# A change to a kernel

A Trainium2 kernel in raw Bass. Each change is traced through the code before it is run; then its result is given, and at the end why.

## The inputs

From the reference program:

~~~python
D_MODEL = 1024
BATCH = 1
SEQ = 1024
DEPTH = 1
DEC_BATCH = 8
DEC_SEQ = 16
PAST_LEN = 512
CHUNK = 64
SB_HEADS = 8
SB_HEAD_DIM = 64
SB_WIDTH = SB_HEADS * SB_HEAD_DIM
SB_Q_BLOCK = 128
HG_HEADS = 4
HG_KEY_DIM = 128
HG_VAL_DIM = 128
HG_KEY_WIDTH = HG_HEADS * HG_KEY_DIM
HG_VAL_WIDTH = HG_HEADS * HG_VAL_DIM
HG_BLOCK = 16
NORM_EPS = 1e-6
IN_SIZES = (SB_WIDTH, SB_WIDTH, SB_WIDTH, SB_WIDTH,
            HG_KEY_WIDTH, HG_KEY_WIDTH, HG_VAL_WIDTH, HG_VAL_WIDTH,
            D_MODEL, D_MODEL)
IN_WIDTH = sum(IN_SIZES)
kernel_name = 'stickbreak_hgrn2_streaming_step'
_drawn_inputs = setup_inputs
def setup_inputs(seed: int = 0) -> dict:
    key = jax.random.key(seed)
    ks = jax.random.split(key, 16)
    f32 = jnp.float32
    nrm = lambda k, shape: jax.random.normal(k, shape, f32)
    return {
        'x_prompt': nrm(ks[0], (BATCH, SEQ, D_MODEL)),
        'x_sample': nrm(ks[1], (DEC_BATCH, DEC_SEQ, D_MODEL)),
        'cache_sb_k': nrm(ks[2], (DEPTH, DEC_BATCH, PAST_LEN, SB_HEADS, SB_HEAD_DIM)),
        'cache_sb_v': nrm(ks[3], (DEPTH, DEC_BATCH, PAST_LEN, SB_HEADS, SB_HEAD_DIM)),
        'state_hgrn': 0.5 * nrm(ks[4], (DEPTH, DEC_BATCH, HG_HEADS, HG_KEY_DIM, HG_VAL_DIM)),
        'g_pre': 1.0 + 0.02 * nrm(ks[5], (DEPTH, D_MODEL)),
        'w_in': nrm(ks[6], (DEPTH, D_MODEL, IN_WIDTH)) * D_MODEL ** -0.5,
        'b_gate': 0.02 * nrm(ks[7], (DEPTH, 2 * D_MODEL)),
        'hg_lb_raw': 0.1 * nrm(ks[8], (DEPTH + 1, HG_KEY_WIDTH)),
        'hg_norm_g': 1.0 + 0.02 * nrm(ks[9], (DEPTH, HG_HEADS, HG_VAL_DIM)),
        'w_branch_a': nrm(ks[10], (DEPTH, SB_WIDTH, D_MODEL)) * SB_WIDTH ** -0.5,
        'w_branch_b': nrm(ks[11], (DEPTH, HG_VAL_WIDTH, D_MODEL)) * HG_VAL_WIDTH ** -0.5,
        'w_out': nrm(ks[12], (DEPTH, D_MODEL, D_MODEL)) * D_MODEL ** -0.5,
        'g_post': 1.0 + 0.02 * nrm(ks[13], (DEPTH, D_MODEL)),
    }
def setup_inputs(seed=0):
    import zlib
    import numpy as np
    out = dict(_drawn_inputs(seed))
    spreads = {}
    factors = {}
    for name, (base, spread) in spreads.items():
        noise = np.random.default_rng([zlib.crc32(name.encode()), seed]).standard_normal(out[name].shape)
        drawn = base * np.exp(spread * noise) if base else spread * noise
        out[name] = jnp.asarray(drawn.astype(out[name].dtype))
    for name, factor in factors.items():
        out[name] = (out[name] * factor).astype(out[name].dtype)
    return out
~~~

## The kernel

This version passes the check below. Parts that the changes do not touch are left out, as marked.

~~~python
from contextlib import ExitStack
import numpy as np
import concourse.bass as bass
from concourse import mybir
F32 = mybir.dt.float32
F32R = mybir.dt.float32r
ALU = mybir.AluOpType
ACT = mybir.ActivationFunctionType
P = 128
D = 1024
SEQ, STREAMS, DSEQ, PAST = 1024, 8, 16, 512
TOK = SEQ + STREAMS * DSEQ
# ... lines 13 to 16 left out
DH = 64
QW = 512
NS = 24
PIECES = 3
EPS = 1e-6
BIG = 3.0e38
# ... lines 23 to 50 left out
def spread(weights, total):
    out, acc, done = [], 0.0, 0
    for w in weights:
        acc += w
        upto = int(round(total * acc / sum(weights)))
# ... lines 56 to 58 left out
B_STEPS = NS + 3
B_PIECES = spread([700 if n < 2 else max(QW - first_col(n), 300) if n < NS else 400 for n in range(B_STEPS)], 12 * PIECES)
# ... lines 61 to 84 left out
def output_product(n):
    return divmod(n, 3) if n < 18 else (6 + n % 2, (n - 18) // 2)
def tile_rank(n):
    wd, j, _ = STEPS[n]
    return 4 * wd + 3 - j
def rows_until(n):
    return sum(tile_rank(i) > 0 for i in range(n + 1))
# ... lines 92 to 97 stand in the diff
STACK_STEPS = (9, 10, 11)
RELOAD_STEPS = (7, 9, 11)
def build(nc, xT, wch, ckT, cv, st, c1, c2, yT, okT, ov, osp, oss, spill):
    with ExitStack() as ctx:
# ... lines 102 to 114 left out
        def over(offset):
            o = [offset]
            def place(name, shape, dt=F32):
                t = at(name, shape, dt, o[0])
                o[0] += 4 * int(np.prod(shape[1:]))
                return t
            return place
        def sem(name):
            return ctx.enter_context(nc.semaphore(name))
# ... lines 124 to 147 left out
        KT_, kt_o = take("KTc", [P, STREAMS, PAST])
        V_, v_o = take("Vc", [P, STREAMS, 4, P])
# ... lines 150 to 152 left out
        qbd, _ = take("qbd", [P, STREAMS, 2, DSEQ])
        kTs, _ = take("kTs", [P, P])
        vs, _ = take("vs", [P, P])
        zAs, _ = take("zAs", [P, P])
        tmpT = [take(f"tmpT{i}", [P, WIN])[0] for i in range(2)]
        negtri_r, _ = take("negtri_r", [P, P], F32R)
        negones_r, _ = take("negones_r", [P, P], F32R)
        bm, _ = take("bm", [P, NBLK + STREAMS])
        be, _ = take("be", [P, NBLK + STREAMS])
        gg, _ = take("gg", [P, NBLK + STREAMS])
        em, _ = take("em", [P, STREAMS])
        bt_o = off[0]
# ... lines 165 to 167 left out
        SUM = [take(f"SUM{h}", [P, QW])[0] for h in range(2)]
        SUH = [take(f"SUH{h}", [P, QW], F32R)[0] for h in range(2)]
        SUL = [take(f"SUL{h}", [P, QW], F32R)[0] for h in range(2)]
        aw_o = off[0]
# ... lines 172 to 187 stand in the diff
        oc_s = place("oc_s", [P, P])
        hsq_s = place("hsq_s", [P, P])
        imaskH = place("imaskH", [P, 8, P], F32R)
        S0s = place("S0s", [P, STREAMS, P])
        oc = place("oc", [P, 4 * P])
        place = over(bt_o)
        imaskL = place("imaskL", [P, 8, P], F32R)
        kendL = [place(f"kendL{i}", [P, P], F32R) for i in range(2)]
        place = over(aw_o)
        hsq = place("hsq", [P, 4 * P])
        hrs = place("hrs", [P, 4 * P])
        place = over(work + 4 * (KT_N + 7) * TOK)
        attm = [place(f"attm{i}", [P, P]) for i in range(3)]
        OC, HSQ, HRS = (oc, oc, oc_s), (hsq, hsq, hsq_s), (hrs, hrs, hrs_s)
        place = over(kt_o)
        xw = [place(f"xw{w}", [P, KT_N, WIN]) for w in range(2)]
        xsq = [place(f"xsq{i}", [P, 2, WIN]) for i in range(2)]
        place = over(bt_o)
# ... lines 206 to 209 left out
        place = over(work)
# ... lines 211 to 213 left out
        place = over(work)
# ... lines 215 to 217 left out
        bank = [ctx.enter_context(nc.psum_tensor(f"bank{i}", [P, 512], F32)) for i in range(8)]
        CH, Z, OB, TB, XB = bank[0:2], bank[2:5], bank[5], bank[6], bank[7]
        OH = (OB, XB)
# ... lines 221 to 224 left out
        ident = cst(C1, k1, "ident")
        bgate, lbraw, hgn, gpre, gpost, eps_col = (cst(C1, k1, n) for n in ("bgate", "lbraw", "hgn", "gpre", "gpost", "eps"))
        negtri, negones, causal, hgmask, hgmask_s, smask, reset, reset_s, rows4, rows8 = (
# ... lines 228 to 268 left out
        s_a = sem("weights")
        s_am = sem("weights_masked")
        s_av = sem("values_added")
# ... lines 272 to 277 left out
        s_spA = sem("gated_a_spilled")
        s_spB = sem("gated_b_spilled")
        s_zs = sem("sample_scores")
        s_Es = sem("sample_exp")
# ... lines 282 to 295 stand in the diff
        s_bmc = sem("block_ends_copied")
        s_A = sem("decay_centred")
        s_ge = sem("block_decay_log")
# ... lines 299 to 303 left out
        s_S0l = sem("state_loaded")
        s_S0m = sem("state_scaled")
# ... lines 306 to 461 left out
        def _(pe):
            def product(g, w, q, n=None):
# ... lines 464 to 469 left out
                for m in range(8 * q, 8 * q + 8):
# ... lines 471 to 478 left out
                    weights = wl[g % 3] if part == 2 else wh[g % 2]
                    rows = xl if part == 1 else xh
# ... lines 481 to 514 left out
            for p in range(PAIRS):
# ... lines 516 to 519 left out
                for n in range(B_STEPS):
# ... lines 521 to 535 left out
                    if 2 <= n <= NS + 1:
# ... lines 537 to 539 left out
                        def add(weights, rows, lo):
                            return nc.tensor.matmul(Z[m % 3][:, lo:QW], weights, rows[:, lo:QW], start=False, stop=True,
                                                    skip_group_check=True)
# ... lines 543 to 546 left out
                        else:
# ... lines 548 to 550 left out
                            if q == 1:
                                pe.wait_ge(s_S, SUMS * p + sums_until(m - 2))
                                add(negones, SUM[h], cs)
                            else:
                                pe.wait_ge(s_Sh, SUM_SPLITS * p + sum_rows_until(m))
                                add(negones_r[:, :], SUH[h], cs)
                                pe.wait_ge(s_Sl, SUM_SPLITS * p + sum_rows_until(m))
                                add(negones_r[:, :], SUL[h], cs)
                            pe.wait_ge(s_spl, SPLITS * p + rows_until(m))
                            i = add(negtri_r[:, :], SPL[m % 2], c0)
# ... lines 561 to 563 left out
                    if n >= 3:
                        m = n - 3
                        wd, j, h = STEPS[m]
                        c0, t = first_col(m), NS * p + m
# ... lines 568 to 579 left out
                        nc.tensor.matmul(OH[h][:, c0:QW], v_nat[:, j * P:(j + 1) * P], Aw[m % 2][:, c0:QW],
                                         start=(j == 4 * wd + 3), stop=(j == 0), skip_group_check=True).then_inc(s_av, 1)
# ... lines 582 to 585 left out
                    turn_recurrence(p, w12)
                late = []
                for m in range(A_STEPS):
                    if m == 0:
# ... lines 590 to 634 stand in the diff
                        before, between, after = {7: (pieces[:mid], [], pieces[mid:]), NT: ([], pieces, [])}.get(
                            c, ([], pieces[:mid], pieces[mid:]))
                        for x in before:
                            product(8 + 8 * p + x // 9, x // 3 % 3, x % 3)
                        if c < NT:
                            pe.wait_ge(s_hke, 2 * (p + 1))
                            need(pe, s_kn, NT * p + c)
                            need(pe, s_knl, NT * p + c)
                            if c >= 7:
                                pe.wait_ge(s_hl, 3 * p + 1)
# ... lines 645 to 652 stand in the diff
                        for x in between:
                            product(8 + 8 * p + x // 9, x // 3 % 3, x % 3)
                        if 1 <= c <= NT:
                            b = c - 1
# ... lines 657 to 660 left out
                            if b < 8:
                                if b >= 2:
                                    pe.wait_ge(s_ch, NBLK * p + 4 * (b - 1))
                                updates = ((Z[b % 2], b % 2),)
                            else:
                                pe.wait_ge(s_ch, NBLK * (p + 1))
                                updates = ((Z[0], 0), (Z[1], 1))
                            for bk, slot in updates:
                                blocks = slice(4 * slot, 4 * slot + 4)
                                for i, (keys, values) in enumerate(((kendH, imaskH), (kendH, imaskL), (kendL, imaskH))):
                                    mm = nc.tensor.matmul(bk[:, :], keys[b % 2][:, :],
# ... lines 672 to 676 left out
                        if 2 <= c <= NT + 1:
# ... lines 678 to 685 left out
                            nc.tensor.matmul(OB[:, o0:o0 + P], i_nat[:, b * P:(b + 1) * P], attm[b % 3][:, :],
                                             start=True, stop=True)
                            if b < 8:
                                for s in range(4):
# ... lines 690 to 692 left out
                                    i = nc.tensor.matmul(OB[:, o0 + BLK * s:o0 + BLK * s + BLK], St[nb % 8][:, :],
                                                         hq[:, nb * BLK:(nb + 1) * BLK], start=False, stop=True,
                                                         skip_group_check=True)
                            else:
                                pe.wait_ge(s_S0m, p + 1)
                                for s in range(STREAMS):
                                    i = nc.tensor.matmul(OB[:, o0 + DSEQ * s:o0 + DSEQ * s + DSEQ], S0s[:, s, :],
                                                         hq[:, SEQ + DSEQ * s:SEQ + DSEQ * s + DSEQ], start=False, stop=True,
                                                         skip_group_check=True)
# ... lines 702 to 721 left out
            for g in range(GATE_G0 + 4, OUT_G0):
# ... lines 723 to 732 left out
                for w in range(NW):
# ... lines 734 to 736 left out
                    for half, bk in ((0, UA[n % 2]), (1, UB[n % 2])):
                        for m in range(12):
# ... lines 739 to 742 left out
                            weights = wl[g % 3] if part == 2 else wh[g % 2]
                            rows = gl if part == 1 else gh
# ... lines 745 to 768 left out
        def _(act):
# ... lines 770 to 774 left out
            def tmp_free(idx):
# ... lines 776 to 778 left out
                half, r = divmod(r, 6)
# ... lines 780 to 807 left out
            def high_parts(pp, what):
# ... lines 809 to 816 left out
                for h in range(2):
                    own, other = slice(DH * h, DH * h + DH), slice(DH * (1 - h), DH * (1 - h) + DH)
# ... lines 819 to 869 left out
            def gated_high(t):
                act.wait_ge(s_gr[t], 16)
                nc.scalar.activation(gh[:, ROW_OF[t], :], graw[:, ROW_OF[t], :], ACT.Copy).then_inc(s_gh, 1)
# ... lines 873 to 885 left out
            nc.scalar.activation(lbv[:, 1:3, :], lbv[:, 1:3, :], ACT.Exp).then_inc(s_lbe, 1)
            act.wait_ge(s_lb, 6)
            nc.scalar.activation(lbv[:, 4, :], lbv[:, 4, :], ACT.Ln).then_inc(s_lbe, 1)
            for w in range(NW):
                act.wait_ge(s_xms, w + 1)
                need(act, s_xn, KT_N * w)
                nc.scalar.activation(xrs[:, :], Z[w][:, 0:WIN], ACT.Ln, scale=-1.0 / D, bias=eps_col).then_inc(s_xln, 1)
                act.wait_ge(s_xln, w + 1)
                nc.scalar.activation(xrs[:, :], xrs[:, :], ACT.Exp, scale=-0.5).then_inc(s_xrs, 1)
# ... lines 895 to 897 left out
                for r in range(4):
                    act.wait_ge(s_xn, KT_N * w + 2 * r + 2)
                    nc.scalar.activation(xh[:, 2 * r:2 * r + 2, w * WIN:(w + 1) * WIN], xw[w][:, 2 * r:2 * r + 2, :],
                                         ACT.Copy).then_inc(s_xhi, 1)
# ... lines 902 to 914 left out
            for p in range(PAIRS):
                recurrence_over(act, p - 1, norm=False)
                late = []
                for n in range(B_STEPS):
                    if n < NS:
                        c0, t = first_col(n), NS * p + n
# ... lines 921 to 923 left out
                        nc.scalar.activation(E[n % 3][:, c0:QW], Z[n % 3][:, c0:QW], ACT.Exp).then_inc(s_E, 1)
                        act.wait_ge(s_E, t + 1)
                        nc.scalar.activation(E[n % 3][:, c0:QW], E[n % 3][:, c0:QW], ACT.Ln, bias=1.0).then_inc(s_L, 1)
                    if 2 <= n <= NS + 1:
                        m = n - 2
                        c0, t = first_col(m), NS * p + m
                        act.wait_ge(s_cum, t + 1)
                        need(act, s_av, t - 1)
                        if m < 2:
                            need(act, s_hg, 3 * p)
                        nc.scalar.activation(Aw[m % 2][:, c0:QW], Z[m % 3][:, c0:QW], ACT.Exp).then_inc(s_a, 1)
# ... lines 935 to 938 left out
                    for w12 in ended(B_PIECES[n]):
                        window_recurrence(p, w12)
                        late.append(divmod(w12, 3))
# ... lines 942 to 965 stand in the diff
                            act.wait_ge(s_kt, NT * p + c + 1)
                            need(act, s_KV, NT * p + c - 1 if c >= 2 else 0)
                            nc.scalar.activation(kendH[c % 2][:, :], XB[:, 0:P], ACT.Copy).then_inc(s_kn, 1)
                        for g in range(3):
                            if c == MS_STEP[g]:
# ... lines 971 to 975 left out
                                nc.scalar.activation(HRS[g][:, 0:n], HRS[g][:, 0:n], ACT.Exp, scale=-0.5).then_inc(s_hr, 1)
                        if c in OUT_STEP:
# ... lines 978 to 981 left out
                            nc.scalar.activation(OC[g][:, 0:n], OB[:, 0:n], ACT.Copy).then_inc(s_oc, 1)
# ... lines 983 to 1009 left out
            for dm in range(7):
                act.wait_ge(s_mg, 3 * dm + 3)
                nc.scalar.activation(xh[:, dm, :], slots[dm][:, :], ACT.Copy).then_inc(s_mh, 1)
            for w in range(NW):
                cols = slice(w * WIN, (w + 1) * WIN)
                act.wait_ge(s_mg, 21 + w + 1)
                nc.scalar.activation(xh[:, 7, cols], slots[7][:, cols], ACT.Copy).then_inc(s_mh, 1)
            def y_rstd(w):
                act.wait_ge(s_yn, w + 1)
                nc.scalar.activation(yrs[w][:, :], Z[w][:, 0:WIN], ACT.Ln, scale=-1.0 / D, bias=eps_col).then_inc(s_yl, 1)
                act.wait_ge(s_yl, w + 1)
                nc.scalar.activation(yrs[w][:, :], yrs[w][:, :], ACT.Exp, scale=-0.5).then_inc(s_yr, 1)
# ... lines 1022 to 1034 left out
        def _(dve):
            V = nc.vector
            def split_weights(g):
# ... lines 1038 to 1041 left out
                V.tensor_tensor(wl[g % 3][:, :, :], wr[g % 3][:, :, :], wh[g % 2][:, :, :].bitcast(F32),
                                ALU.subtract).then_inc(s_wlo, 1)
# ... lines 1044 to 1052 left out
            def low_parts(pp, what):
                dve.wait_ge(s_qkh, 6 * pp + (2, 6)[what])
                if what == 0:
                    for h in range(2):
                        own, other = slice(DH * h, DH * h + DH), slice(DH * (1 - h), DH * (1 - h) + DH)
# ... lines 1058 to 1061 left out
                for n, (h, dst) in enumerate(((1, 1), (1, 0), (0, 1), (0, 0))):
                    own, to = slice(DH * h, DH * h + DH), slice(DH * dst, DH * dst + DH)
# ... lines 1064 to 1078 left out
            def values_low(p, c):
                dve.wait_ge(s_im, NT * p + c + 1)
                blocks, rows, b0 = (4, rows4, 4 * (c % 2)) if c < 8 else (8, rows8, 0)
# ... lines 1082 to 1109 left out
            for w in range(NW):
# ... lines 1111 to 1115 left out
                for k in range(KT_N):
                    V.scalar_tensor_tensor(xw[w][:, k, :], xw[w][:, k, :], gpre[:, k:k + 1], xrs[:, 0:WIN],
                                           ALU.mult, ALU.mult).then_inc(s_xn, 1)
# ... lines 1119 to 1131 left out
            for p in range(PAIRS):
                recurrence_over(dve, p - 1, norm=False)
                late = []
                for n in range(B_STEPS):
                    if n < NS:
# ... lines 1137 to 1140 left out
                        if diagonal(n):
                            i.then_inc(s_sp1, 1)
                            dve.wait_ge(s_sp1, DIAGS * p + diagonals_until(n))
                            V.tensor_tensor(e[:, c0:c0 + P], e[:, c0:c0 + P], causal, ALU.mult).then_inc(s_sp, 1)
                        else:
                            i.then_inc(s_sp, 1)
                        if q > 0:
# ... lines 1148 to 1151 left out
                            V.tensor_tensor(SPL[n % 2][:, c0:QW], e[:, c0:QW], SPH[n % 2][:, c0:QW].bitcast(F32),
                                            ALU.subtract).then_inc(s_spl, 1)
                        if q > 1:
# ... lines 1155 to 1158 left out
                            V.tensor_tensor(SUL[h][:, cs:QW], SUM[h][:, cs:QW], SUH[h][:, cs:QW].bitcast(F32),
                                            ALU.subtract).then_inc(s_Sl, 1)
                    if n >= 3:
                        wd, j, h = STEPS[n - 3]
                        if j == 0 and h == 1:
                            dve.wait_ge(s_silu, 6 * p + 3)
                            dve.wait_ge(s_av, NS * p + n - 2)
                            for g in range(2):
                                r = slice(DH * g, DH * g + DH)
                                i = V.tensor_tensor(zA[r, wd * QW:(wd + 1) * QW], OH[g][r, :], zA[r, wd * QW:(wd + 1) * QW],
                                                    ALU.mult)
                            i.then_inc(s_gA, 1)
                    if n == 12:
# ... lines 1172 to 1174 left out
                        need(dve, s_zs, 3 * p)
# ... lines 1176 to 1178 left out
                        for h in range(2):
                            r = slice(DH * h, DH * h + DH)
                            V.tensor_copy(qbd[r, :, h, :], qT[r, SEQ:TOK].rearrange("d (i t) -> d i t", t=DSEQ)).then_inc(s_cp, 1)
                        V.tensor_copy(kTs[:, :], kT[:, SEQ:TOK]).then_inc(s_cp, 1)
                        V.tensor_copy(vs[:, :], v_nat[:, SEQ:TOK]).then_inc(s_cp, 1)
# ... lines 1184 to 1193 left out
                for m in range(A_STEPS):
                    if m == 0:
                        dve.wait_ge(s_lf, 3 * (p + 1))
                        for c in range(NT):
# ... lines 1198 to 1203 stand in the diff
                        V.tensor_copy(bm[:, 0:NBLK], bp[:, :, BLK // 2 - 1]).then_inc(s_bmc, 1)
                        V.tensor_copy(bm[:, NBLK:], bs[:, :, DSEQ // 2 - 1]).then_inc(s_bmc, 1)
                        V.tensor_copy(be[:, 0:NBLK], bp[:, :, BLK - 1]).then_inc(s_bmc, 1)
                        V.tensor_copy(be[:, NBLK:], bs[:, :, DSEQ - 1]).then_inc(s_bmc, 1)
                        dve.wait_ge(s_bmc, 4 * (p + 1))
                        V.tensor_tensor(bp, bp, bm[:, 0:NBLK, None].broadcast_to([P, NBLK, BLK]), ALU.subtract).then_inc(s_A, 1)
                        V.tensor_tensor(bs, bs, bm[:, NBLK:, None].broadcast_to([P, STREAMS, DSEQ]), ALU.subtract).then_inc(s_A, 1)
                        V.tensor_tensor(be[:, :], be[:, :], bm[:, :], ALU.subtract).then_inc(s_ge, 1)
                        dve.wait_ge(s_ge, 2 * p + 1)
                        V.tensor_tensor(be[:, 0:NBLK - 1], be[:, 0:NBLK - 1], bm[:, 1:NBLK], ALU.add).then_inc(s_ge, 1)
# ... lines 1214 to 1240 stand in the diff
                        V.tensor_tensor(lf[:, 0:SEQ].rearrange("c (n t) -> c n t", t=BLK), kb[:, 0:SEQ].rearrange("c (n t) -> c n t", t=BLK),
                                        gg[:, 0:NBLK, None].broadcast_to([P, NBLK, BLK]), ALU.mult).then_inc(s_hke, 1)
                        V.tensor_tensor(lf[:, SEQ:TOK].rearrange("c (n t) -> c n t", t=DSEQ), kb[:, SEQ:TOK].rearrange("c (n t) -> c n t", t=DSEQ),
# ... lines 1244 to 1257 stand in the diff
                            dve.wait_ge(s_at, NT * p + c + 1)
                            if c >= 3:
                                dve.wait_ge(s_h3, NT * p + c - 2)
                            V.scalar_tensor_tensor(attm[c % 3][:, :], Z[2][:, 0:P], BIG, hgmask if c < 8 else hgmask_s,
                                                   ALU.min, ALU.mult).then_inc(s_atm, 1)
# ... lines 1263 to 1265 left out
                            V.tensor_tensor(kendL[c % 2][:, :], XB[:, 0:P], kendH[c % 2][:, :].bitcast(F32),
                                            ALU.subtract).then_inc(s_knl, 1)
                            if c < 8:
                                values_low(p, c)
                        if 1 <= c <= 8:
# ... lines 1271 to 1274 left out
                            for s in range(4):
# ... lines 1276 to 1279 left out
                                V.scalar_tensor_tensor(St[(n + 1) % 8][:, :], St[n % 8][:, :], gg[:, n:n + 1],
                                                       Z[b % 2][:, s * P:(s + 1) * P], ALU.mult, ALU.add).then_inc(s_ch, 1)
                        if c == NT + 1:
                            dve.wait_ge(s_h3, NT * (p + 1))
                            V.tensor_tensor(S0s[:, :, :], S0s[:, :, :], gg[:, NBLK:, None].broadcast_to([P, STREAMS, P]),
                                            ALU.mult).then_inc(s_ss1, 1)
                            dve.wait_ge(s_ss1, p + 1)
                            dve.wait_ge(s_KV, NT * (p + 1))
                            for half in range(2):
                                s = S0s[:, 4 * half:4 * half + 4, :].rearrange("c i v -> c (i v)")
                                V.tensor_tensor(s, Z[half][:, :], s, ALU.add).then_inc(s_ss, 1)
                        if c == 8:
                            values_low(p, c)
                        if c in MS_STEP:
# ... lines 1294 to 1297 left out
                            V.tensor_tensor(OC[g][:, 0:n], OC[g][:, 0:n], HRS[g][:, 0:n], ALU.mult).then_inc(s_hg1, 1)
                            dve.wait_ge(s_hg1, 3 * p + g + 1)
                            dve.wait_ge(s_silu, 6 * p + 6)
                            V.scalar_tensor_tensor(zB[:, t0 * P:t1 * P], OC[g][:, 0:n], hgn[:, p:p + 1], zB[:, t0 * P:t1 * P],
                                                   ALU.mult, ALU.mult).then_inc(s_hg, 1)
# ... lines 1303 to 1319 left out
            def products(dm, w):
# ... lines 1321 to 1325 left out
                V.tensor_tensor(a, UA[n % 2][:, 0:WIN], a, ALU.mult).then_inc(s_ma, 1)
                V.tensor_tensor(b, UB[n % 2][:, 0:WIN], b, ALU.mult).then_inc(s_mb, 1)
            def merged_low(dm, cols=slice(0, TOK), n=None):
                dve.wait_ge(s_mh, dm + 1 if n is None else n)
                V.tensor_tensor(xl[:, dm, cols], slots[dm][:, cols], xh[:, dm, cols].bitcast(F32), ALU.subtract).then_inc(s_ml, 1)
# ... lines 1331 to 1351 left out
            for w in range(NW):
# ... lines 1353 to 1355 left out
                for lo, hi in ((0, 3), (3, 6)):
                    V.tensor_tensor(y[:, lo:hi, :], y[:, lo:hi, :], yrs[w][:, None, :].broadcast_to([P, hi - lo, WIN]),
                                    ALU.mult).then_inc(s_yg, 1)
                    dve.wait_ge(s_yg, 2 * w + (1 if lo == 0 else 2))
                    if w == 0:
                        dve.wait_ge(s_xr, 16)
                    V.tensor_tensor(y[:, lo:hi, :], y[:, lo:hi, :], x[:, lo:hi, :], ALU.add).then_inc(s_yo, 1)
        @block.gpsimd
        def _(pool):
            G = nc.gpsimd
            def silu_product(n, idx, half, z):
                pool.wait_ge(s_sg, half + 1)
                pool.wait_ge(s_ev, n + 1)
                G.tensor_tensor(z, z, tmpT[idx % 2][:, :], ALU.mult).then_inc(s_silu, 1)
# ... lines 1370 to 1377 left out
            for m in range(3, 3 * NW):
# ... lines 1379 to 1381 left out
                G.tensor_tensor(xsa[w % 2][:, :, :], xsa[w % 2][:, :, :], xsq[(3 * w + r) % 2][:, :, :], ALU.add).then_inc(s_xsa, 1)
            for w12 in range(12):
                window_attention(0, w12)
            for p in range(PAIRS):
                def later_sum(n):
                    h, q = STEPS[n][2], tile_rank(n)
                    c0, t = first_col(n), NS * p + n
                    src, dst = E[n % 3], SUM[h]
                    pool.wait_ge(s_sp, t + 1)
                    if q == 0:
                        need(pool, s_Sl, SUM_SPLITS * p + sum_rows_until(n))
                        G.tensor_copy(dst[:, c0:QW], src[:, c0:QW]).then_inc(s_S, 1)
# ... lines 1394 to 1399 left out
                    lo = first_col(n - 2)
                    if lo > c0:
                        G.tensor_copy(dst[:, c0:lo], src[:, c0:lo])
                    G.tensor_tensor(dst[:, lo:QW], dst[:, lo:QW], src[:, lo:QW], ALU.add).then_inc(s_S, 1)
                recurrence_over(pool, p - 1, norm=False)
                for n in range(B_STEPS):
                    if 2 <= n <= NS + 1 and diagonal(n - 2):
                        m = n - 2
                        c0 = first_col(m)
                        pool.wait_ge(s_a, NS * p + m + 1)
                        G.tensor_tensor(Aw[m % 2][:, c0:c0 + P], Aw[m % 2][:, c0:c0 + P], causal, ALU.mult).then_inc(s_am, 1)
                    if 1 <= n <= NS and tile_rank(n - 1) == 1:
                        later_sum(n - 1)
                    if n < NS and STEPS[n][1] > 0 and tile_rank(n) != 1:
                        later_sum(n)
                    for w12 in ended(B_PIECES[n]):
# ... lines 1416 to 1432 stand in the diff
                    if 2 <= m < NT + 2:
                        c = m - 2
                        blocks, rows = (4, rows4) if c < 8 else (8, rows8)
                        if c == 0:
                            pool.wait_ge(s_te, 6 * (p + 1))
                            pool.wait_ge(s_zs, 3 * (p + 1))
# ... lines 1439 to 1441 left out
                        G.tensor_tensor(imaskH[:, b0:b0 + blocks, :],
                                        i_nat[:, None, c * P:(c + 1) * P].broadcast_to([P, blocks, P]),
                                        rows[:, :, None].broadcast_to([P, blocks, P]), ALU.mult).then_inc(s_im, 1)
# ... lines 1445 to 1447 left out
            for dm in range(8):
                for w in range(NW):
# ... lines 1450 to 1452 left out
                    G.tensor_tensor(slots[dm][:, cols], slots[dm][:, cols], slots[GATE_B_SLOT[dm]][:, cols], ALU.add).then_inc(s_mg, 1)
            def add_square(k, w):
                pool.wait_ge(s_yq, (3 * k + w if k < 6 else 18 + 2 * w) + 1)
                need(pool, s_ya, 3 * (k - 2) + w + 1)
                G.tensor_tensor(ysa[w][:, :], ysa[w][:, :], ysq[w][:, :], ALU.add).then_inc(s_ya, 1)
            def finish(w):
# ... lines 1459 to 1461 left out
                G.tensor_tensor(y, y, yrs[w][:, None, :].broadcast_to([P, 2, WIN]), ALU.mult).then_inc(s_yg3, 1)
                pool.wait_ge(s_yg3, w + 1)
                G.tensor_tensor(y, y, x, ALU.add).then_inc(s_yo3, 1)
# ... lines 1465 to 1474 left out
def constants():
    c2 = np.zeros((P, C2_W), np.float32)
    s, t = np.arange(P)[:, None], np.arange(P)[None, :]
    def put(name, value):
        o, n = C2[name]
        c2[:, o:o + n] = value
    put("negtri", -(s >= t).astype(np.float32))
    put("negones", -1.0)
    put("causal", s < t)
# ... lines 1484 to 1490 stand in the diff
    put("rows8", s // DSEQ == np.arange(8)[None, :])
    return c2
def chunk_weights(w_in, wa, wb, w_out):
# ... lines 1494 to 1517 left out
def kernel(x_prompt, x_sample, cache_sb_k, cache_sb_v, state_hgrn, g_pre, w_in, b_gate, hg_lb_raw, hg_norm_g,
# ... lines 1519 to 1523 left out
    for name, value in (("ident", np.eye(P, dtype=np.float32)), ("bgate", np.asarray(b_gate)[0].reshape(16, P).T),
# ... lines 1525 to 1529 left out
    ck = np.asarray(cache_sb_k)[0].reshape(STREAMS, PAST, PAIRS, P)
# ... lines 1531 to 1557 left out
~~~

## The check

Each version is built for the chip and then run in the instruction-level simulator with its race detector on. The run must end, and the outputs must be finite and agree with the reference within bounds. A version can fail by a data race, a semaphore race, a deadlock, NaN or inf, wrong values, a read of memory that it has not written, or a refusal by the build. The simulator fills memory that was never written with NaN and refuses most reads of bytes that still belong to an earlier tile. The race detector takes semaphore waits and drains, with what follows from them, as order. Queue order serves between TensorE's matmuls and transposes, except in the row-tile case below; on another engine it does not order a compute instruction's write after an earlier compute instruction's read, whatever the distance. It also counts as data races, when nothing orders them, two engines on one PSUM bank and 32-partition quadrant, reads included; two matmuls from different row tiles of one tiling mode into one bank and quadrant; and two Pool instructions in which different Q7 cores both read or both write the same 16 partitions, the cores being counted from each operand's start partition. A wait on an engine's compute instruction covers its earlier compute instructions. Most reads of SBUF or PSUM bytes last written under another tensor's name are refused, padding included.

## Change 1, to the kernel above

~~~diff
--- before.py
+++ after.py
@@ -92,6 +92,7 @@
 def sum_rows_until(n):
     return sum(tile_rank(i) > 1 for i in range(n + 1))
 SPLITS, SUM_SPLITS = rows_until(NS - 1), sum_rows_until(NS - 1)
+SW = PAST + P
 GROUPS = ((0, 4), (4, 8), (8, 9))
 OUT_STEP = (5, 9, 10)
 MS_STEP = (6, 10, 11)
@@ -172,16 +173,12 @@
         Aw = [take(f"Aw{i}", [P, QW])[0] for i in range(2)]
         hrs_s, _ = take("hrs_s", [P, P])
         place = over(bt_o)
-        Es = place("Es", [P, 5, 256])
-        SPs = place("SPs", [P, 5, 256])
-        SUs = place("SUs", [P, 3, 256])
+        Es = place("Es", [P, 2, SW])
+        CUs = place("CUs", [P, 2, SW])
+        As = place("As", [P, 5, 256])
         EK = place("EK", [P, TOK])
         EQ = place("EQ", [P, TOK])
-        SPsH = place("SPsH", [P, 5, 256], F32R)
-        SUsH = place("SUsH", [P, 3, 256], F32R)
-        place = over(bt_o + 4 * 5 * 256)
-        SPsL = place("SPsL", [P, 5, 256], F32R)
-        SUsL = place("SUsL", [P, 3, 256], F32R)
+        Os = place("Os", [P, 256])
         place = over(kt_o)
         St = [place(f"St{i}", [P, P]) for i in range(8)]
         kendH = [place(f"kendH{i}", [P, P], F32R) for i in range(2)]
@@ -282,14 +279,14 @@
         s_Ls = sem("sample_log")
         s_sps = sem("sample_softplus")
         s_spm = sem("sample_softplus_masked")
-        s_Ss = sem("sample_later_sum")
-        s_sphs = sem("sample_softplus_high")
-        s_spls = sem("sample_softplus_low")
-        s_Shs = sem("sample_later_sum_high")
-        s_Sls = sem("sample_later_sum_low")
+        s_scu = sem("sample_softplus_summed")
         s_cs = sem("sample_log_weights")
         s_as = sem("sample_weights")
         s_asm = sem("sample_weights_masked")
+        s_ast = sem("sample_weights_turned")
+        s_ate = sem("sample_weights_turned_in_sbuf")
+        s_oso = sem("sample_out_in_sbuf")
+        s_ost = sem("sample_out_turned")
         s_os = sem("sample_values_added")
         s_gs = sem("sample_gated")
         s_scan = sem("decay_scanned")
@@ -590,45 +587,39 @@
                         attention_over(pe, p)
                         pe.wait_ge(s_cp, 5 * (p + 1))
                         pe.wait_ge(s_kv[0], 16 * (p + 1))
-                        qall = qbd[:, :, :, :].rearrange("p i h t -> p (i h t)")
-                        nc.tensor.matmul(Z[2][:, 0:256], kTs[:, :], qall, start=True, stop=True).then_inc(s_zs, 1)
-                        for half in (1, 0):
-                            for j2 in range(2):
-                                for s in range(STREAMS):
-                                    o = 256 * j2 + 32 * s
-                                    i = nc.tensor.matmul(Z[half][:, o:o + 32], KT_[:, s, P * (2 * half + j2):P * (2 * half + j2 + 1)],
-                                                         qall[:, 32 * s:32 * s + 32], start=(j2 == 0 and s == 0), stop=True,
-                                                         skip_group_check=True)
+                        for g in range(2):
+                            own = qbd[:, 4 * g:4 * g + 4, :, :].rearrange("p i h t -> p (i h t)")
+                            i = nc.tensor.matmul(Z[2][:, P * g:P * g + P], own, kTs[:, :], start=True, stop=True)
+                        i.then_inc(s_zs, 1)
+                        for g in range(2):
+                            for r in range(4):
+                                q = qbd[:, 4 * g + r, :, :].rearrange("p h t -> p (h t)")
+                                i = nc.tensor.matmul(Z[g][32 * r:32 * r + 32, :], q, KT_[:, 4 * g + r, :], start=True, stop=True)
                             i.then_inc(s_zs, 1)
                     if m == 1:
-                        pe.wait_ge(s_sphs, p + 1)
-                        pe.wait_ge(s_spls, p + 1)
-                        nc.tensor.matmul(Z[2][:, 0:256], negtri_r[:, :], SPsH[:, 4, :], start=False, stop=True,
-                                         skip_group_check=True)
-                        nc.tensor.matmul(Z[2][:, 0:256], negtri_r[:, :], SPsL[:, 4, :], start=False, stop=True,
-                                         skip_group_check=True).then_inc(s_cs, 1)
-                        for j in (3, 2, 1, 0):
-                            bk = Z[j // 2][:, 256 * (j % 2):256 * (j % 2) + 256]
-                            if j == 2:
-                                pe.wait_ge(s_Shs, p + 1)
-                                pe.wait_ge(s_Sls, p + 1)
-                            for weights, rows in ((negtri_r, SPsH[:, j, :]), (negtri_r, SPsL[:, j, :]),
-                                                  (negones_r, SPsH[:, 4, :] if j == 3 else SUsH[:, 2 - j, :]),
-                                                  (negones_r, SPsL[:, 4, :] if j == 3 else SUsL[:, 2 - j, :])):
-                                i = nc.tensor.matmul(bk, weights[:, :], rows, start=False, stop=True, skip_group_check=True)
-                            if j % 2 == 0:
-                                i.then_inc(s_cs, 1)
+                        for g in range(2):
+                            pe.wait_ge(s_asm, 2 * p + g + 1)
+                            for j in range(4):
+                                nc.tensor.transpose(Z[g][:, P * j:P * j + P], Es[:, g, P * j:P * j + P], ident)
+                            nc.tensor.transpose(Z[2][:, P * g:P * g + P], Es[:, g, PAST:SW], ident).then_inc(s_ast, 1)
                     if m == 2:
                         pe.wait_ge(s_gA, 2 * (p + 1))
-                        pe.wait_ge(s_asm, p + 1)
-                        nc.tensor.matmul(OB[:, 0:256], vs[:, :], Es[:, 4, :], start=True, stop=True)
+                        pe.wait_ge(s_ate, 2 * (p + 1))
+                        for g in range(2):
+                            nc.tensor.matmul(OB[:, P * g:P * g + P], As[:, 4, P * g:P * g + P], vs[:, :], start=(g == 0), stop=True,
+                                             skip_group_check=True)
                         pe.wait_ge(s_kv[1], 16 * (p + 1))
-                        pe.wait_ge(s_as, 3 * (p + 1))
                         for j in (3, 2, 1, 0):
-                            for s in range(STREAMS):
-                                i = nc.tensor.matmul(OB[:, 32 * s:32 * s + 32], V_[:, s, j, :], Es[:, j, 32 * s:32 * s + 32],
-                                                     start=False, stop=True, skip_group_check=True)
+                            for n in range(STREAMS):
+                                g, r = divmod(n, 4)
+                                i = nc.tensor.matmul(OB[32 * r:32 * r + 32, P * g:P * g + P], As[:, j, 32 * n:32 * n + 32],
+                                                     V_[:, n, j, :], start=False, stop=True, skip_group_check=True)
                         i.then_inc(s_os, 1)
+                    if m == 3:
+                        pe.wait_ge(s_oso, p + 1)
+                        for g in range(2):
+                            i = nc.tensor.transpose(OB[:, 2 * P + P * g:2 * P + P * g + P], Os[:, P * g:P * g + P], ident)
+                        i.then_inc(s_ost, 1)
                     if m >= 3:
                         c = m - 3
                         pieces, mid = A_PIECES[m], len(A_PIECES[m]) // 2
@@ -645,8 +636,6 @@
                             nc.tensor.transpose(XB[:, 0:P], lf[:, c * P:(c + 1) * P], ident).then_inc(s_kt, 1)
                             pe.wait_ge(s_hqd, p + 1)
                             pe.wait_ge(s_hki, p + 1)
-                            if c == 0:
-                                pe.wait_ge(s_as, 3 * (p + 1))
                             need(pe, s_atm, NT * p + c)
                             nc.tensor.matmul(Z[2][:, 0:P], kb[:, c * P:(c + 1) * P], hq[:, c * P:(c + 1) * P],
                                              start=True, stop=True).then_inc(s_at, 1)
@@ -942,24 +931,27 @@
                 attention_over(act, p)
                 for m in range(A_STEPS):
                     if m == 0:
-                        for r, (bk, lo, n) in enumerate(((Z[2], 4, 1), (Z[1], 2, 2), (Z[0], 0, 2))):
-                            e = Es[:, lo:lo + n, :].rearrange("s j c -> s (j c)")
+                        parts = [(Es[:, :, PAST:SW], Z[2][:, 0:256].rearrange("r (g c) -> r g c", g=2))]
+                        parts += [(Es[:, g, 0:PAST], Z[g][:, :]) for g in range(2)]
+                        for r, (e, z) in enumerate(parts):
                             act.wait_ge(s_zs, 3 * p + r + 1)
-                            nc.scalar.activation(e, bk[:, 0:256 * n], ACT.Exp).then_inc(s_Es, 1)
+                            nc.scalar.activation(e, z, ACT.Exp).then_inc(s_Es, 1)
                             act.wait_ge(s_Es, 3 * p + r + 1)
                             nc.scalar.activation(e, e, ACT.Ln, bias=1.0).then_inc(s_Ls, 1)
+                    if m == 1:
+                        for g in range(2):
+                            act.wait_ge(s_cs, 2 * p + g + 1)
+                            nc.scalar.activation(Es[:, g, :], CUs[:, g, :], ACT.Exp).then_inc(s_as, 1)
+                        for g in range(2):
+                            act.wait_ge(s_ast, 2 * p + g + 1)
+                            nc.scalar.activation(As[:, 0:4, P * g:P * g + P], Z[g][:, :].rearrange("s (j c) -> s j c", j=4), ACT.Copy)
+                            nc.scalar.activation(As[:, 4, P * g:P * g + P], Z[2][:, P * g:P * g + P], ACT.Copy).then_inc(s_ate, 1)
                         act.wait_ge(s_ge, 2 * (p + 1))
                         nc.scalar.activation(gg[:, :], be[:, :], ACT.Exp).then_inc(s_EX, 1)
                         nc.scalar.activation(em[:, :], bm[:, NBLK:], ACT.Exp).then_inc(s_EX, 1)
                         act.wait_ge(s_A, 2 * (p + 1))
                         nc.scalar.activation(EK[:, :], lf[:, :], ACT.Exp, scale=-1.0).then_inc(s_EX, 1)
                         nc.scalar.activation(EQ[:, :], lf[:, :], ACT.Exp).then_inc(s_EX, 1)
-                    if m == 1:
-                        act.wait_ge(s_sps, 3 * (p + 1))
-                        for r, (bk, lo, n) in enumerate(((Z[2], 4, 1), (Z[1], 2, 2), (Z[0], 0, 2))):
-                            act.wait_ge(s_cs, 3 * p + r + 1)
-                            nc.scalar.activation(Es[:, lo:lo + n, :].rearrange("s j c -> s (j c)"), bk[:, 0:256 * n],
-                                                 ACT.Exp).then_inc(s_as, 1)
                     if m >= 3:
                         c = m - 3
                         if c < NT:
@@ -1198,6 +1190,24 @@
                             cols = slice(c * P, (c + 1) * P)
                             V.tensor_tensor_scan(lf[:, cols], reset if c < 8 else reset_s, lf[:, cols], 0.0,
                                                  ALU.mult, ALU.add).then_inc(s_scan, 1)
+                        dve.wait_ge(s_Ls, 3 * p + 1)
+                        own = Es[:, :, PAST:SW]
+                        V.scalar_tensor_tensor(own, own, 88.0, Z[2][:, 0:256].rearrange("r (g c) -> r g c", g=2),
+                                               ALU.min, ALU.max).then_inc(s_sps, 1)
+                        dve.wait_ge(s_sps, 3 * p + 1)
+                        V.tensor_tensor(own, own, smask.rearrange("r (g c) -> r g c", g=2), ALU.mult).then_inc(s_spm, 1)
+                        for g in range(2):
+                            e = Es[:, g, 0:PAST]
+                            dve.wait_ge(s_Ls, 3 * p + g + 2)
+                            V.scalar_tensor_tensor(e, e, 88.0, Z[g][:, :], ALU.min, ALU.max).then_inc(s_sps, 1)
+                            dve.wait_ge(s_sps, 3 * p + g + 2)
+                            dve.wait_ge(s_spm, p + 1)
+                            V.tensor_tensor_scan(CUs[:, g, ::-1], reset[:, 1:2].broadcast_to([P, SW]), Es[:, g, ::-1], 0.0,
+                                                 ALU.mult, ALU.add).then_inc(s_scu, 1)
+                            dve.wait_ge(s_scu, 2 * p + g + 1)
+                            V.tensor_tensor(CUs[:, g, 0:PAST], Z[g][:, :], CUs[:, g, 0:PAST], ALU.subtract)
+                            V.tensor_tensor(CUs[:, g, PAST:SW], Z[2][:, P * g:P * g + P], CUs[:, g, PAST:SW],
+                                            ALU.subtract).then_inc(s_cs, 1)
                         dve.wait_ge(s_scan, NT * (p + 1))
                         bp = lf[:, 0:SEQ].rearrange("c (n t) -> c n t", t=BLK)
                         bs = lf[:, SEQ:TOK].rearrange("c (n t) -> c n t", t=DSEQ)
@@ -1214,27 +1224,11 @@
                         dve.wait_ge(s_zs, 3 * (p + 1))
                         need(dve, s_so, 16 * p)
                         V.memset(St[0][:, :], 0.0).then_inc(s_S0, 1)
-                        for r, (bk, lo, n) in enumerate(((Z[2], 4, 1), (Z[1], 2, 2), (Z[0], 0, 2))):
-                            dve.wait_ge(s_Ls, 3 * p + r + 1)
-                            V.scalar_tensor_tensor(SPs[:, lo:lo + n, :].rearrange("s j c -> s (j c)"),
-                                                   Es[:, lo:lo + n, :].rearrange("s j c -> s (j c)"), 88.0, bk[:, 0:256 * n],
-                                                   ALU.min, ALU.max).then_inc(s_sps, 1)
-                            if r == 0:
-                                dve.wait_ge(s_sps, 3 * p + 1)
-                                V.tensor_tensor(SPs[:, 4, :], SPs[:, 4, :], smask, ALU.mult).then_inc(s_spm, 1)
-                        dve.wait_ge(s_spm, p + 1)
-                        dve.wait_ge(s_sps, 3 * (p + 1))
-                        dve.wait_ge(s_av, NS * (p + 1))
-                        V.tensor_copy(SPsH[:, :, :], SPs[:, :, :]).then_inc(s_sphs, 1)
-                        dve.wait_ge(s_sphs, p + 1)
-                        dve.wait_ge(s_Ss, 3 * (p + 1))
-                        V.tensor_tensor(SPsL[:, :, :], SPs[:, :, :], SPsH[:, :, :].bitcast(F32), ALU.subtract).then_inc(s_spls, 1)
-                        V.tensor_copy(SUsH[:, :, :], SUs[:, :, :]).then_inc(s_Shs, 1)
-                        dve.wait_ge(s_Shs, p + 1)
-                        V.tensor_tensor(SUsL[:, :, :], SUs[:, :, :], SUsH[:, :, :].bitcast(F32), ALU.subtract).then_inc(s_Sls, 1)
                     if m == 1:
-                        dve.wait_ge(s_as, 3 * p + 1)
-                        V.tensor_tensor(Es[:, 4, :], Es[:, 4, :], smask, ALU.mult).then_inc(s_asm, 1)
+                        for g in range(2):
+                            dve.wait_ge(s_as, 2 * p + g + 1)
+                            V.scalar_tensor_tensor(Es[:, g, PAST:SW], Es[:, g, PAST:SW], BIG, smask[:, P * g:P * g + P],
+                                                   ALU.min, ALU.mult).then_inc(s_asm, 1)
                         dve.wait_ge(s_EX, 4 * (p + 1))
                         V.tensor_tensor(kb[:, :], kb[:, :], EK[:, :], ALU.mult).then_inc(s_hki, 1)
                         dve.wait_ge(s_hki, p + 1)
@@ -1244,14 +1238,17 @@
                                         gg[:, NBLK:, None].broadcast_to([P, STREAMS, DSEQ]), ALU.mult).then_inc(s_hke, 1)
                     if m == 2:
                         dve.wait_ge(s_os, p + 1)
+                        V.tensor_copy(Os[:, :], OB[:, 0:256]).then_inc(s_oso, 1)
+                        dve.wait_ge(s_S0l, 16 * (p + 1))
+                        V.tensor_tensor(S0s[:, :, :], S0s[:, :, :], em[:, :, None].broadcast_to([P, STREAMS, P]), ALU.mult).then_inc(s_S0m, 1)
+                    if m == 3:
+                        dve.wait_ge(s_ost, p + 1)
                         dve.wait_ge(s_cp, 5 * (p + 1))
-                        ob = OB[:, 0:256].rearrange("d (i h t) -> d i h t", h=2, t=DSEQ)
+                        ob = OB[:, 256:512].rearrange("d (i h t) -> d i h t", h=2, t=DSEQ)
                         for h in range(2):
                             r = slice(DH * h, DH * h + DH)
                             z = zAs[r, :].rearrange("d (i t) -> d i t", t=DSEQ)
                             V.tensor_tensor(z, ob[r, :, h, :], z, ALU.mult).then_inc(s_gs, 1)
-                        dve.wait_ge(s_S0l, 16 * (p + 1))
-                        V.tensor_tensor(S0s[:, :, :], S0s[:, :, :], em[:, :, None].broadcast_to([P, STREAMS, P]), ALU.mult).then_inc(s_S0m, 1)
                     if m >= 3:
                         c = m - 3
                         if c < NT:
@@ -1416,17 +1413,6 @@
                         window_recurrence(p, w12)
                 attention_over(pool, p)
                 for m in range(A_STEPS):
-                    if m == 0:
-                        pool.wait_ge(s_spm, p + 1)
-                        for q, j in enumerate((3, 2, 1)):
-                            if q == 0:
-                                pool.wait_ge(s_sps, 3 * p + 2)
-                                last = SPs[:, 4, :]
-                            else:
-                                pool.wait_ge(s_sps, 3 * p + (2 if j >= 2 else 3))
-                                pool.wait_ge(s_Ss, 3 * p + q)
-                                last = SUs[:, q - 1, :]
-                            G.tensor_tensor(SUs[:, q, :], last, SPs[:, j, :], ALU.add).then_inc(s_Ss, 1)
                     if m == 1:
                         pool.wait_ge(s_EX, 4 * (p + 1))
                         G.tensor_tensor(hq[:, :], hq[:, :], EQ[:, :], ALU.mult).then_inc(s_hqd, 1)
@@ -1484,7 +1470,7 @@
     put("hgmask", (s <= t) & (s // BLK == t // BLK))
     put("hgmask_s", (s <= t) & (s // DSEQ == t // DSEQ))
     col = np.arange(256)[None, :]
-    put("smask", (s // DSEQ == col // 32) & (s % DSEQ < col % DSEQ))
+    put("smask", (4 * (col // P) + s // 32 == col % P // DSEQ) & (col % DSEQ < s % DSEQ))
     put("reset", np.broadcast_to(t % BLK != 0, (P, P)))
     put("reset_s", np.broadcast_to(t % DSEQ != 0, (P, P)))
     put("rows4", s // BLK == np.arange(4)[None, :])
~~~

### Trace

1. The hunks in order.
- `SW = PAST + P` = 640.
- Over `bt_o`: `Es`, `CUs` [P,2,640], `As` [P,5,256], `EK`, `EQ`, `Os` [P,256]; the split tiles go.
- New semaphores `s_scu`, `s_ast`, `s_ate`, `s_oso`, `s_ost`.
- PE: m=0 scores with queries on partitions into Z[2], Z[0], Z[1]; m=1 transposes of `Es` into the same banks; m=2 value products into `OB[:, 0:256]`; m=3 transposes of `Os` into `OB[:, 256:512]`.
- PE c=0 loses `wait_ge(s_as, 3*(p+1))`.
- ACT: Exp/Ln at m=0; Exp of `CUs`, copies into `As` and the gg/em/EK/EQ block at m=1.
- DVE m=0: min/max, mask, reversed scan, subtracts.
- DVE: split block removed; masking at m=1; `Os` copy at m=2; gating at m=3.
- Pool: the `SUs` sums go.
- `smask` is rewritten.

2. Bytes from `bt_o`, with TOK = 1152: `Es` 0–5120, `CUs` 5120–10240, `As` 10240–15360, `EK` 15360–19968, `EQ` 19968–24576, `Os` 24576–25600. The old end was 5120+5120+3072+4608+4608+5120+3072 = 30720, so the footprint shrinks. `imaskL` holds 0–4096 and `kendL` 4096–5120, both over `Es`. `EK` moved from 13312 to 15360. The tiles of lines 165 to 167 are left out, so the attention tiles beneath cannot be mapped.

3. PSUM during m=0, for p=0. PE raises `s_zs` to 1 (Z[2]), 2 (Z[0]), 3 (Z[1]). Can ACT and DVE read one bank together? ACT reads Z[2] in part 0, and its Ln gives `s_Ls`=1. DVE's first Z[2] read waits `s_Ls >= 1`. DVE reads Z[g] after `s_Ls >= g+2`, which follows ACT's Exp of Z[g]. ACT's part 2 reads Z[1] while DVE reads Z[0] and Z[2]: different banks. The four score matmuls per group write partitions 32r..32r+32 with K=128, all in one row tile, each clearing only its own quadrant. Those waits keep the banks apart.

4. SBUF during m=0. The scan reads `Es[:, g]` after `s_sps >= g+2` and `s_spm >= 1`. The subtracts wait on `s_scu`. Per pair the counts are `s_sps` 3, `s_scu` 2, `s_cs` 2, which match the wait formulas; for p=3, g=1 the scan waits `s_sps >= 12`, and ACT waits `s_cs >= 8`. ACT's Exp overwrites `Es[:, g]` after `s_cs`, which follows the scan's read through `s_scu`. `reset[:, 1:2]` is 1 since `1 % BLK != 0`. On reversed or broadcast scan operands the Trainium skill does not say; that stays an open build risk.

5. PE m=1, g=0. It waits `pe.wait_ge(s_asm, 2 * p + 1)`, then writes Z[0] and `Z[2][:, 0:128]`. The chain behind `s_asm`=1 looks short: `s_cs`=1, then `s_as`=1. Could DVE's g=1 subtract still be reading `Z[2][:, 128:256]`? The `s_asm` increment sits on a DVE instruction issued after all of DVE's m=0 block, and a wait on an engine's compute instruction covers its earlier compute instructions. ACT's Z reads of m=0 precede `s_as`=1, and DVE waited on that. This suspicion is closed by the position of `s_asm`.

6. ACT m=1 copies against PE m=1, p=0.
- PE g=0 ends with `transpose(Z[2][:, 0:128], ...).then_inc(s_ast, 1)`, so `s_ast`=1.
- ACT g=0: `act.wait_ge(s_ast, 1)`, then reads `Z[0][:, :]`, then `Z[2][:, 0:128]`, with `s_ate`=1 on the latter.
- PE g=1: its only wait is `pe.wait_ge(s_asm, 2)`. It writes Z[1] four times, then `transpose(Z[2][:, 128:256], Es[:, 1, PAST:SW], ident)`, giving `s_ast`=2.

Is ACT's read of `Z[2][:, 0:128]` ordered with PE's write of `Z[2][:, 128:256]`? Read before write: `s_asm`=2 follows `s_as`=2, ACT's second Exp, which comes before the copies in ACT's program, so it covers neither copy. PE's first wait on `s_ate` is at m=2, after the write. The m=1 block is printed whole in the diff. Write before read: ACT's g=0 copy waits only for `s_ast >= 1`, and the g=1 write is what produces 2. Neither order exists.

7. Both accesses are in `bank[4]` over all 128 partitions, so they share all four quadrants. The Trainium skill, "PSUM — Partial Sum Buffer", states that a TensorE write and a ScalarE read of one bank and quadrant collide even at disjoint columns, and the check counts such a pair as a data race. The unordered pair is present for every p, first at p=0, whatever the timing.

8. PE m=2. `As` is read after `s_ate >= 2(p+1)`, which covers all four copies. The g=0 matmul with `start=True` clears the bits of the OB bank on four quadrants; g=1 without start finds columns 128:256 clear and overwrites; the 32 later products accumulate. `As[:, j, 32n:32n+32]` equals column 128g+32r, the query block of stream 4g+r. The indexing agrees.

9. m=3 on OB. DVE copies `OB[:, 0:256]` after `s_os`; PE's transposes wait `s_oso`; DVE's gating read waits `s_ost`. After the transpose, partitions are (h, d) and columns (g, r, h, t), matching `d (i h t)`. The next PE write of OB, at c=2, has its waits in lines 678 to 685, which are left out. `Os` is written before it is read.

10. The removed wait at c=0 guarded `Z[2][:, 0:P]`. PE has already passed `s_ate >= 2(p+1)` at m=2, after ACT's last Z[2] read, so that write stays ordered. `imaskL` and `kendL` overwrite `Es` after `s_kt` or `s_im`; `kendL` follows PE's c=0 transpose and therefore the m=1 reads of `Es`. The removed `dve.wait_ge(s_av, ...)` guarded bytes from 22528; `Os` is now written only after `s_os`, later in PE order than every `s_av` matmul.

11. Deadlock? ACT m=1 needs `s_cs`, `s_ast`, `s_ge`, `s_A`. DVE gives `s_cs`, `s_ge` and `s_A` in m=0 and both `s_asm` increments before waiting on `s_EX`. PE gives `s_ast` from `s_asm` alone. Each wait is fed by an earlier step, so no cycle forms.

12. `smask`. Row s = (r, h, t), column = (g, key). The test `4g + s//32 == key//16` picks the own stream, and `key%16 < t` is strict, as before. The reversed inclusive scan matches `negtri`'s `s >= t`. A masked own-block entry may reach a large Exp, but `min` with BIG precedes the multiply by 0, which keeps it finite.

13. Weighing. The values, counts and wait graph hold on the printed lines. A refusal of the reversed scan at build would come first but rests on no stated rule. The Z[2] pair of steps 6 and 7 is certain on every schedule: ACT's copy of `Z[2][:, 0:128]` and PE's g=1 transpose into `Z[2][:, 128:256]` have no semaphore between them. The forecast is a data race by PSUM bank conflict at m=1 of the first pair.

Verdict before the run: it fails with a data race (chance of passing: 5 in 100).

### Result

The version failed with a data race.

~~~text
PsumBankConflict: PSUM bank conflict (core 0): Activation READ(bank4) and the earlier PE WRITE(bank4) both use PSUM bank 4, partitions 0-31, and nothing orders them: the earlier instruction is PE instruction #812 and engine Activation is only synchronized with PE instructions through #807.
Prior Instruction I-1541 :  PE Matmult out=[dt.float32@bank4_set+128:[[512, 128], [1, 128]]] in=[dt.float32@k1_59_set:[[173, 128], [1, 128]], dt.float32@Es_118_set+1152:[[1280, 128], [1, 128]]] start_tensor_calc=True stop_tensor_calc=True is_transpose=True tile_size=(128, 128) tile_position=(0, 0)  update:S[sample_weights_turned]++1
Current Instruction I-8606 : ACT Activation out=[dt.float32@As_120_set+1024:[[1280, 128], [1, 128]]] in=[dt.float32@bank4_set:[[512, 128], [1, 128]], 0, 1, 0] func=ActivationFunctionType.Copy  update:S[sample_weights_turned_in_sbuf]++1
~~~

## Trying a fix

Steps 6 and 7 found this. PE #812, raising `s_ast`, is the g=1 transpose into `Z[2][:, 128:256]` (bank4+128); ACT I-8606 copies `Z[2][:, 0:128]` at g=0, synchronized through #807, the g=0 transpose. The copies must wait for both groups.

~~~diff
--- before.py
+++ after.py
@@ -944,5 +944,5 @@
                             nc.scalar.activation(Es[:, g, :], CUs[:, g, :], ACT.Exp).then_inc(s_as, 1)
                         for g in range(2):
-                            act.wait_ge(s_ast, 2 * p + g + 1)
+                            act.wait_ge(s_ast, 2 * (p + 1))
                             nc.scalar.activation(As[:, 0:4, P * g:P * g + P], Z[g][:, :].rearrange("s (j c) -> s j c", j=4), ACT.Copy)
                             nc.scalar.activation(As[:, 4, P * g:P * g + P], Z[2][:, P * g:P * g + P], ACT.Copy).then_inc(s_ate, 1)
~~~

With `s_ast >= 2 * (p + 1)` every ACT copy follows all ten transposes of the pair, and PE next writes these banks after `s_ate`. No cycle arises: PE's g=1 needs `s_asm`, fed by the two Exps that ACT issues before its copies. No count or byte changes. The remaining risk is a fault hidden behind the first, likely in the OB handover at c=2, whose waits are left out, or in the overlaid tiles. Chance of passing: 77 in 100.

The patched version passed the check.

The run confirms the diagnosis in the simulator; the patched version was not run on a chip. The patch cures the fault but orders more than needed. "The copies must wait for both groups" is too wide: only the g=0 copy of `Z[2][:, 0:128]` lacked a wait. The g=0 copy of `Z[0]` now also waits for PE's g=1 transposes, none of which writes that bank. The forecast's doubt about OB at c=2 guessed at left-out waits; no such fault showed.

## Why change 1 failed

The rule comes from the check and from the Trainium skill, "PSUM — Partial Sum Buffer": a TensorE write and a ScalarE read of one bank and quadrant collide even at disjoint columns. Before the change ACT evacuated `Z[2][:, 0:256]` in one Exp after `s_cs`, behind PE's last write there, and PE's next write at c=0 waited for `s_as`.

A chip would be harmed where the two overlap: by that page it raises `PSUM_COLLISION` and colliding reads mostly return wrong data (not run).

The trace in hindsight. Steps 6 and 7 decided it, and they hold.

The build doubt of steps 4 and 13 about the reversed scan with a broadcast operand is settled for the build and the simulator: the failing version built, and the patched version keeps those lines and passed. The same pass supports the indexing and `smask` checks of steps 8 and 12 and the cycle check of step 11.

Steps 2 and 9 named left-out lines and left them open. In step 10 the ordering of `imaskL` follows from the printed `dve.wait_ge(s_at, NT * p + c + 1)`, which DVE passes before `values_low(p, c)` and which comes after PE's m=1 reads of `Es`.

Step 10 is incomplete on the bytes from 22528: it names only `Os`, but by step 2 `EQ` now reaches 24576. ACT writes `EQ` after its `s_ast` waits, which are later in PE order than every `s_av` matmul, so the conclusion holds.

To carry over. When one engine fills parts of one PSUM bank and another engine reads each part after a semaphore count of its own, check each read against the later writes to the other parts: where the two share a 32-partition quadrant, each such write must be ordered before the read or after it, even at disjoint columns.
